# Layer d (conformer convolution): draining of pending convolution work against the four PSUM accumulators, and depth of the pool-tap buffers

A Trainium2 kernel in Tile, reviewed for correctness before it was run.

## The reference

~~~python
import jax, jax.numpy as jnp
from jax import lax
import numpy as np
D_MODEL = 1024
BATCH = 1
SEQ = 256
DEPTH = 4
DEC_BATCH = 1
DEC_SEQ = 64
PAST_LEN = 512
CHUNK = 64
N_META = 16
N_MIXERS = 4
EXPAND = 2
E_WIDTH = EXPAND * D_MODEL
EPS = 1e-6
A_HEADS = 16
A_DK = E_WIDTH // A_HEADS
A_DV = E_WIDTH // A_HEADS
A_BLOCK = 16
B_WIDTH = E_WIDTH
B_BLOCKS = 8
B_BS = B_WIDTH // B_BLOCKS
B_CONV = 4
B_C = 8.0
C_HEADS = 16
C_NOPE = 128
C_ROPE = 64
C_V = E_WIDTH // C_HEADS
C_Q_LORA = 512
C_KV_LORA = 256
C_SCALE = (C_NOPE + C_ROPE) ** -0.5
ROPE_BASE = 10000.0
Q_BLOCK = 128
PAD_CHUNK = 2 ** 30
D_WIDTH = E_WIDTH
D_CONV = 31
NL_A = (DEPTH + 3) // 4
NL_B = (DEPTH + 2) // 4
NL_C = (DEPTH + 1) // 4
NL_D = DEPTH // 4
kernel_name = "hybrid_streaming_encoder_step"
F32 = jnp.float32
def rmsnorm(x, g):
    xf = x.astype(F32)
    y = xf * lax.rsqrt(jnp.mean(xf * xf, axis=-1, keepdims=True) + EPS)
    return (y * g.astype(F32)).astype(x.dtype)
def layernorm(x, g, b):
    xf = x.astype(F32)
    mu = jnp.mean(xf, axis=-1, keepdims=True)
    xc = xf - mu
    var = jnp.mean(xc * xc, axis=-1, keepdims=True)
    return (xc * lax.rsqrt(var + EPS) * g.astype(F32) + b.astype(F32)).astype(x.dtype)
def causal_dwconv(x_ext, w, b):
    c = x_ext.shape[-1]
    out = lax.conv_general_dilated(x_ext, w[:, None, :].astype(x_ext.dtype), window_strides=(1,),
                                   padding="VALID", dimension_numbers=("NWC", "WIO", "NWC"),
                                   feature_group_count=c)
    return out + b.astype(x_ext.dtype)
def rope_tables(pos):
    inv = 1.0 / (ROPE_BASE ** (jnp.arange(0, C_ROPE, 2, dtype=F32) / C_ROPE))
    ang = pos.astype(F32)[:, None] * inv[None, :]
    return jnp.cos(ang), jnp.sin(ang)
def apply_rope(x, cos, sin):
    xf = x.astype(F32)
    x1, x2 = jnp.split(xf, 2, axis=-1)
    return jnp.concatenate([x1 * cos - x2 * sin, x1 * sin + x2 * cos], axis=-1).astype(x.dtype)
def hgrn2_recurrence(q, k, lf, v, s0):
    bsz, t = q.shape[:2]
    nb = -(-t // A_BLOCK)
    pad = nb * A_BLOCK - t
    def blocks(z):
        z = jnp.pad(z, ((0, 0), (0, pad), (0, 0), (0, 0)))
        z = z.reshape(bsz, nb, A_BLOCK, A_HEADS, z.shape[-1])
        return jnp.transpose(z, (1, 0, 3, 2, 4))
    tri = jnp.tril(jnp.ones((A_BLOCK, A_BLOCK), dtype=bool))
    def step(s, inp):
        qb, kb, lfb, vb = inp
        cum = jnp.cumsum(lfb, axis=2)
        qt = qb * jnp.exp(cum)
        kt = kb * jnp.exp(-cum)
        att = jnp.where(tri, jnp.einsum("bhld,bhmd->bhlm", qt, kt), 0.0)
        o = jnp.einsum("bhld,bhdv->bhlv", qt, s) + jnp.einsum("bhlm,bhmv->bhlv", att, vb)
        last = cum[:, :, -1:, :]
        s_new = jnp.exp(last[:, :, 0, :])[..., None] * s + jnp.einsum("bhmd,bhmv->bhdv", kb * jnp.exp(last - cum), vb)
        return s_new, o
    s_fin, o = lax.scan(step, s0, (blocks(q), blocks(k), blocks(lf), blocks(v)))
    o = jnp.transpose(o, (1, 0, 3, 2, 4)).reshape(bsz, nb * A_BLOCK, A_HEADS, A_DV)[:, :t]
    return o, s_fin
def hgrn2_mixer(u, w_in, lb, norm_g, w_out, s0):
    bsz, t, _ = u.shape
    q, f, i, g = jnp.split(u @ w_in, 4, axis=-1)
    lb = lb.astype(F32)
    fg = lb + (1.0 - lb) * jax.nn.sigmoid(f.astype(F32))
    heads = lambda z: z.reshape(bsz, t, A_HEADS, -1)
    o, s_fin = hgrn2_recurrence(heads(jax.nn.silu(q.astype(F32))), heads(1.0 - fg), heads(jnp.log(fg)),
                                heads(i.astype(F32)), s0.astype(F32))
    o = rmsnorm(o, norm_g).reshape(bsz, t, E_WIDTH).astype(u.dtype)
    y = (o * jax.nn.silu(g)) @ w_out
    return y, s_fin.astype(u.dtype)
def rglru_mixer(u, w_in, conv_w, conv_b, wa, ba, wx, bx, lam, w_out, h0, buf, reset_first):
    bsz, t, _ = u.shape
    xb, gb = jnp.split(u @ w_in, 2, axis=-1)
    ext = jnp.concatenate([buf.astype(xb.dtype), xb], axis=1)
    new_buf = ext[:, -(B_CONV - 1):]
    xc = causal_dwconv(ext, conv_w, conv_b)
    xblk = xc.reshape(bsz, t, B_BLOCKS, B_BS)
    r = jax.nn.sigmoid((jnp.einsum("btnc,ncd->btnd", xblk, wa).reshape(bsz, t, B_WIDTH) + ba).astype(F32))
    ig = jax.nn.sigmoid((jnp.einsum("btnc,ncd->btnd", xblk, wx).reshape(bsz, t, B_WIDTH) + bx).astype(F32))
    log_a = -B_C * r * jax.nn.softplus(-lam.astype(F32))
    a = jnp.exp(log_a)
    mult = jnp.sqrt(-jnp.expm1(2.0 * log_a))
    if reset_first:
        mult = mult.at[:, 0].set(1.0)
    bterm = mult * ig * xc.astype(F32)
    bterm = bterm.at[:, 0].add(a[:, 0] * h0.astype(F32))
    def combine(left, right):
        al, bl = left
        ar, br = right
        return al * ar, ar * bl + br
    _, h = lax.associative_scan(combine, (a, bterm), axis=1)
    y = (h.astype(u.dtype) * jax.nn.silu(gb)) @ w_out
    return y, h[:, -1].astype(u.dtype), new_buf
def mla_mixer(u, w_in, q_norm, kv_norm, w_uq, w_uk, w_uv, w_out, cache_c, cache_pe, pos, q_chunk, k_chunk_cache):
    bsz, t, _ = u.shape
    i1 = C_Q_LORA
    i2 = i1 + C_KV_LORA
    i3 = i2 + C_ROPE
    q_lat, kv_lat, k_pe, g = jnp.split(u @ w_in, [i1, i2, i3], axis=-1)
    q = (rmsnorm(q_lat, q_norm) @ w_uq).reshape(bsz, t, C_HEADS, C_NOPE + C_ROPE)
    cos, sin = rope_tables(pos)
    q_nope = q[..., :C_NOPE]
    q_pe = apply_rope(q[..., C_NOPE:], cos[:, None, :], sin[:, None, :])
    c_kv = rmsnorm(kv_lat, kv_norm)
    k_pe = apply_rope(k_pe, cos, sin)
    keys_c = jnp.concatenate([cache_c.astype(c_kv.dtype), c_kv], axis=1)
    keys_pe = jnp.concatenate([cache_pe.astype(k_pe.dtype), k_pe], axis=1)
    k_chunk = jnp.concatenate([k_chunk_cache, q_chunk])
    w_uk_h = w_uk.reshape(C_KV_LORA, C_HEADS, C_NOPE)
    w_uv_h = w_uv.reshape(C_KV_LORA, C_HEADS, C_V)
    nq = -(-t // Q_BLOCK)
    pad = nq * Q_BLOCK - t
    def blocks(z):
        z = jnp.pad(z, ((0, 0), (0, pad), (0, 0), (0, 0)))
        return jnp.moveaxis(z.reshape(bsz, nq, Q_BLOCK, C_HEADS, z.shape[-1]), 1, 0)
    qc = jnp.pad(q_chunk, (0, pad), constant_values=PAD_CHUNK).reshape(nq, Q_BLOCK)
    def attend(args):
        qn, qp, qcb = args
        q_abs = jnp.einsum("bqhn,lhn->bqhl", qn, w_uk_h)
        s = (jnp.einsum("bqhl,bkl->bhqk", q_abs, keys_c, preferred_element_type=F32)
             + jnp.einsum("bqhr,bkr->bhqk", qp, keys_pe, preferred_element_type=F32)) * C_SCALE
        mask = k_chunk[None, :] <= qcb[:, None]
        p = jax.nn.softmax(jnp.where(mask, s, -jnp.inf), axis=-1).astype(keys_c.dtype)
        o_lat = jnp.einsum("bhqk,bkl->bqhl", p, keys_c)
        return jnp.einsum("bqhl,lhv->bqhv", o_lat, w_uv_h)
    o = lax.map(attend, (blocks(q_nope), blocks(q_pe), qc))
    o = jnp.moveaxis(o, 0, 1).reshape(bsz, nq * Q_BLOCK, C_HEADS * C_V)[:, :t]
    y = (o * jax.nn.silu(g)) @ w_out
    return y, c_kv, k_pe
def conformer_mixer(u, w_in, conv_w, conv_b, ln_g, ln_b, w_out, buf):
    a, b, g = jnp.split(u @ w_in, 3, axis=-1)
    v = a * jax.nn.sigmoid(b)
    ext = jnp.concatenate([buf.astype(v.dtype), v], axis=1)
    new_buf = ext[:, -(D_CONV - 1):]
    c = causal_dwconv(ext, conv_w, conv_b)
    c = jax.nn.silu(layernorm(c, ln_g, ln_b))
    y = (c * jax.nn.silu(g)) @ w_out
    return y, new_buf
def trunk(x, pos, q_chunk, k_chunk_cache, reset_first, st, p, lb):
    new = {"hgrn": [], "rg_h": [], "rg_conv": [], "mla_c": [], "mla_pe": [], "conf": []}
    for layer in range(DEPTH):
        kind, j = layer % N_MIXERS, layer // N_MIXERS
        u = rmsnorm(x, p["norm_pre"][layer])
        if kind == 0:
            y, s = hgrn2_mixer(u, p["a_w_in"][j], lb[j], p["a_norm_g"][j], p["a_w_out"][j], st["hgrn"][j])
            new["hgrn"].append(s)
        elif kind == 1:
            y, h, buf = rglru_mixer(u, p["b_w_in"][j], p["b_conv_w"][j], p["b_conv_b"][j], p["b_wa"][j],
                                    p["b_ba"][j], p["b_wx"][j], p["b_bx"][j], p["b_lambda"][j], p["b_w_out"][j],
                                    st["rg_h"][j], st["rg_conv"][j], reset_first)
            new["rg_h"].append(h)
            new["rg_conv"].append(buf)
        elif kind == 2:
            y, c, pe = mla_mixer(u, p["c_w_in"][j], p["c_q_norm"][j], p["c_kv_norm"][j], p["c_w_uq"][j],
                                 p["c_w_uk"][j], p["c_w_uv"][j], p["c_w_out"][j], st["mla_c"][j], st["mla_pe"][j],
                                 pos, q_chunk, k_chunk_cache)
            new["mla_c"].append(c)
            new["mla_pe"].append(pe)
        else:
            y, buf = conformer_mixer(u, p["d_w_in"][j], p["d_conv_w"][j], p["d_conv_b"][j], p["d_ln_g"][j],
                                     p["d_ln_b"][j], p["d_w_out"][j], st["conf"][j])
            new["conf"].append(buf)
        x = x + rmsnorm(y, p["norm_post"][layer])
    return x, new
def setup_inputs(seed: int = 0) -> dict:
    key = jax.random.key(seed)
    ks = iter(list(jax.random.split(key, 48)))
    def nrm(shape, scale):
        return jax.random.normal(next(ks), shape, F32) * scale
    def gain(shape):
        return 1.0 + nrm(shape, 0.05)
    u_lam = jax.random.uniform(next(ks), (NL_B, B_WIDTH), F32, minval=0.9, maxval=0.999)
    s_lam = u_lam ** (1.0 / B_C)
    b_lambda = jnp.log(s_lam) - jnp.log1p(-s_lam)
    return {
        "x_prompt": nrm((BATCH, SEQ, D_MODEL), 1.0),
        "x_sample": nrm((DEC_BATCH, DEC_SEQ, D_MODEL), 1.0),
        "state_hgrn": nrm((NL_A, DEC_BATCH, A_HEADS, A_DK, A_DV), 0.3),
        "state_rglru_h": nrm((NL_B, DEC_BATCH, B_WIDTH), 0.5),
        "state_rglru_conv": nrm((NL_B, DEC_BATCH, B_CONV - 1, B_WIDTH), 1.0),
        "cache_mla_latent": nrm((NL_C, DEC_BATCH, N_META + PAST_LEN, C_KV_LORA), 1.0),
        "cache_mla_rope": nrm((NL_C, DEC_BATCH, N_META + PAST_LEN, C_ROPE), 1.0),
        "state_conformer_conv": nrm((NL_D, DEC_BATCH, D_CONV - 1, D_WIDTH), 0.5),
        "meta_tokens": nrm((N_META, D_MODEL), 1.0),
        "norm_pre": gain((DEPTH, D_MODEL)),
        "norm_post": gain((DEPTH, D_MODEL)),
        "a_w_in": nrm((NL_A, D_MODEL, 4 * E_WIDTH), D_MODEL ** -0.5),
        "a_lb_logits": nrm((NL_A + 1, A_HEADS * A_DK), 0.5),
        "a_norm_g": gain((NL_A, A_DV)),
        "a_w_out": nrm((NL_A, E_WIDTH, D_MODEL), E_WIDTH ** -0.5),
        "b_w_in": nrm((NL_B, D_MODEL, 2 * B_WIDTH), D_MODEL ** -0.5),
        "b_conv_w": nrm((NL_B, B_CONV, B_WIDTH), B_CONV ** -0.5),
        "b_conv_b": nrm((NL_B, B_WIDTH), 0.01),
        "b_wa": nrm((NL_B, B_BLOCKS, B_BS, B_BS), B_BS ** -0.5),
        "b_ba": nrm((NL_B, B_WIDTH), 0.01),
        "b_wx": nrm((NL_B, B_BLOCKS, B_BS, B_BS), B_BS ** -0.5),
        "b_bx": nrm((NL_B, B_WIDTH), 0.01),
        "b_lambda": b_lambda,
        "b_w_out": nrm((NL_B, B_WIDTH, D_MODEL), B_WIDTH ** -0.5),
        "c_w_in": nrm((NL_C, D_MODEL, C_Q_LORA + C_KV_LORA + C_ROPE + C_HEADS * C_V), D_MODEL ** -0.5),
        "c_q_norm": gain((NL_C, C_Q_LORA)),
        "c_kv_norm": gain((NL_C, C_KV_LORA)),
        "c_w_uq": nrm((NL_C, C_Q_LORA, C_HEADS * (C_NOPE + C_ROPE)), C_Q_LORA ** -0.5),
        "c_w_uk": nrm((NL_C, C_KV_LORA, C_HEADS * C_NOPE), C_KV_LORA ** -0.5),
        "c_w_uv": nrm((NL_C, C_KV_LORA, C_HEADS * C_V), C_KV_LORA ** -0.5),
        "c_w_out": nrm((NL_C, C_HEADS * C_V, D_MODEL), (C_HEADS * C_V) ** -0.5),
        "d_w_in": nrm((NL_D, D_MODEL, 3 * D_WIDTH), D_MODEL ** -0.5),
        "d_conv_w": nrm((NL_D, D_CONV, D_WIDTH), D_CONV ** -0.5),
        "d_conv_b": nrm((NL_D, D_WIDTH), 0.01),
        "d_ln_g": gain((NL_D, D_WIDTH)),
        "d_ln_b": nrm((NL_D, D_WIDTH), 0.01),
        "d_w_out": nrm((NL_D, D_WIDTH, D_MODEL), D_WIDTH ** -0.5),
    }
def reference(x_prompt, x_sample, state_hgrn, state_rglru_h, state_rglru_conv, cache_mla_latent, cache_mla_rope,
              state_conformer_conv, meta_tokens, norm_pre, norm_post, a_w_in, a_lb_logits, a_norm_g, a_w_out,
              b_w_in, b_conv_w, b_conv_b, b_wa, b_ba, b_wx, b_bx, b_lambda, b_w_out,
              c_w_in, c_q_norm, c_kv_norm, c_w_uq, c_w_uk, c_w_uv, c_w_out,
              d_w_in, d_conv_w, d_conv_b, d_ln_g, d_ln_b, d_w_out):
    p = {"norm_pre": norm_pre, "norm_post": norm_post,
         "a_w_in": a_w_in, "a_norm_g": a_norm_g, "a_w_out": a_w_out,
         "b_w_in": b_w_in, "b_conv_w": b_conv_w, "b_conv_b": b_conv_b, "b_wa": b_wa, "b_ba": b_ba,
         "b_wx": b_wx, "b_bx": b_bx, "b_lambda": b_lambda, "b_w_out": b_w_out,
         "c_w_in": c_w_in, "c_q_norm": c_q_norm, "c_kv_norm": c_kv_norm, "c_w_uq": c_w_uq,
         "c_w_uk": c_w_uk, "c_w_uv": c_w_uv, "c_w_out": c_w_out,
         "d_w_in": d_w_in, "d_conv_w": d_conv_w, "d_conv_b": d_conv_b, "d_ln_g": d_ln_g, "d_ln_b": d_ln_b,
         "d_w_out": d_w_out}
    lb = jnp.cumsum(jax.nn.softmax(a_lb_logits.astype(F32), axis=0), axis=0)
    bp, dt = x_prompt.shape[0], x_prompt.dtype
    t_p = N_META + x_prompt.shape[1]
    xp = jnp.concatenate([jnp.broadcast_to(meta_tokens.astype(dt)[None], (bp, N_META, D_MODEL)), x_prompt], axis=1)
    pos_p = jnp.arange(t_p, dtype=jnp.int32)
    qc_p = jnp.concatenate([jnp.full((N_META,), -1, jnp.int32),
                            jnp.arange(x_prompt.shape[1], dtype=jnp.int32) // CHUNK])
    st_p = {"hgrn": [jnp.zeros((bp, A_HEADS, A_DK, A_DV), dt) for _ in range(NL_A)],
            "rg_h": [jnp.zeros((bp, B_WIDTH), dt) for _ in range(NL_B)],
            "rg_conv": [jnp.zeros((bp, B_CONV - 1, B_WIDTH), dt) for _ in range(NL_B)],
            "mla_c": [jnp.zeros((bp, 0, C_KV_LORA), dt) for _ in range(NL_C)],
            "mla_pe": [jnp.zeros((bp, 0, C_ROPE), dt) for _ in range(NL_C)],
            "conf": [jnp.zeros((bp, D_CONV - 1, D_WIDTH), dt) for _ in range(NL_D)]}
    yp, newp = trunk(xp, pos_p, qc_p, jnp.zeros((0,), jnp.int32), True, st_p, p, lb)
    past = cache_mla_latent.shape[2] - N_META
    t_s = x_sample.shape[1]
    pos_s = N_META + past + jnp.arange(t_s, dtype=jnp.int32)
    qc_s = jnp.full((t_s,), past // CHUNK, jnp.int32)
    kcc_s = jnp.concatenate([jnp.full((N_META,), -1, jnp.int32), jnp.arange(past, dtype=jnp.int32) // CHUNK])
    st_s = {"hgrn": [state_hgrn[j] for j in range(NL_A)],
            "rg_h": [state_rglru_h[j] for j in range(NL_B)],
            "rg_conv": [state_rglru_conv[j] for j in range(NL_B)],
            "mla_c": [cache_mla_latent[j] for j in range(NL_C)],
            "mla_pe": [cache_mla_rope[j] for j in range(NL_C)],
            "conf": [state_conformer_conv[j] for j in range(NL_D)]}
    ys, news = trunk(x_sample, pos_s, qc_s, kcc_s, False, st_s, p, lb)
    return (yp[:, N_META:], ys,
            jnp.stack(newp["hgrn"]), jnp.stack(news["hgrn"]),
            jnp.stack(newp["rg_h"]), jnp.stack(news["rg_h"]),
            jnp.stack(newp["rg_conv"]), jnp.stack(news["rg_conv"]),
            jnp.stack(newp["mla_c"]), jnp.stack(news["mla_c"]),
            jnp.stack(newp["mla_pe"]), jnp.stack(news["mla_pe"]),
            jnp.stack(newp["conf"]), jnp.stack(news["conf"]))
_drawn_inputs = setup_inputs
def setup_inputs(seed=0):
    import zlib
    import numpy as np
    out = dict(_drawn_inputs(seed))
    spreads = {}
    factors = {'b_ba': 25.839, 'b_bx': 8.0, 'd_conv_b': 6.625, 'd_ln_b': 8.0}
    for name, (base, spread) in spreads.items():
        noise = np.random.default_rng([zlib.crc32(name.encode()), seed]).standard_normal(out[name].shape)
        drawn = base * np.exp(spread * noise) if base else spread * noise
        out[name] = __import__('jax').numpy.asarray(drawn.astype(out[name].dtype))
    for name, factor in factors.items():
        out[name] = (out[name] * factor).astype(out[name].dtype)
    return out
~~~

## The kernel before

This version deadlocked:

~~~text
DeadlockException: Deadlock detected!
Tile cv_13073 (needed by I-13074, InstMatmult from kernel.py::260) is waiting for a slot of tag 'cv' (without tag= or offset=, a tile's tag is its name) of pool 'd_cv' (bufs=4); all of that tag's slots are held by cv_12550, cv_12731, cv_12885, cv_13028.
Tile wraw_13376 (needed by I-13377, InstDMACopy from kernel.py::194) is waiting for a slot of tag 'wraw' (without tag= or offset=, a tile's tag is its name) of pool 'wstage' (bufs=3); all of that tag's slots are held by wraw_13007, wraw_13170, wraw_13329.
If the tiles on a line above must be live at the same time, raise bufs= for their tag or give some of them another tag.
  line 1342, in kernel: build(nc, arrays)
  line 1331, in build: with tile.TileContext(nc) as tc, ExitStack() as ctx:
~~~

Parts that the change does not touch are left out, as marked.

~~~python
import math
from contextlib import ExitStack
import numpy as np
import concourse.bacc as bacc
import concourse.bass as bass
import concourse.tile as tile
from concourse import mybir
F32 = mybir.dt.float32
F32R = mybir.dt.float32r
I32 = mybir.dt.int32
AF = mybir.ActivationFunctionType
OP = mybir.AluOpType
AX = mybir.AxisListType.X
PSUM = bass.MemoryType.PSUM
D = 1024
E = 2048
NS = 64
NP = 272
NT = NS + NP
NMETA = 16
NCACHE = 528
KD = D // 128
KE = E // 128
EPS = 1e-6
C_SCALE = 192.0 ** -0.5
DTAP = 31
PE_TAPS = 8
PE_TAPS_END = 16
POOL_TAPS = 6
LN_SET = "natural_log_exp_and_others"
MPAR = {"a": 2, "b": 4, "c": 2, "d": 4}
VEC = {}
# ... lines 33 to 38 left out
NVEC = _n
# ... lines 40 to 43 left out
def layer_groups(layer):
# ... lines 45 to 48 left out
    elif layer == "b":
        for n in range(8):
# ... lines 51 to 53 left out
            if n < 6:
                g += [("bg", 2 * n, 1024), ("bg", 2 * n + 1, 1024)]
        g += [("bg", j, 1024) for j in (12, 13, 14)] + [("bw", 7, 1024), ("bg", 15, 1024)]
    elif layer == "c":
        g += [("cq", i, 1024) for i in range(4)] + [("ck", i, 1024) for i in range(2)] + [("cp", 0, 1024)]
# ... lines 59 to 62 left out
        for p in range(8):
            g += cg()
            g += [("cun", p + 1, 1024), ("cup", p + 1, 512)] if p < 7 else cg()
            if p % 2 and p < 7:
                g += [("cuk", (p + 1) // 2, 1024), ("cuv", (p + 1) // 2, 1024)]
            elif p in (0, 2, 4):
# ... lines 69 to 81 left out
def group_array(name, i, w):
    if name in ("aq", "af", "ai", "ag"):
        return _kxm(w["a_w_in"][0], 2048 * "qfig".index(name[1]) + 128 * i, 128)
    if name in ("bx", "bg"):
        return _kxm(w["b_w_in"][0], (0 if name == "bx" else 2048) + 128 * i, 128)
    if name == "bw":
# ... lines 88 to 162 left out
OUTS = {"y": (128, KD, NT), "hg": (2, 128, 16, 128), "rh": (128, 2, 16), "rc": (128, 2, 16, 3), "lat": (128, 2, NT),
# ... lines 164 to 177 left out
class Weights:
    STAGE, SPLIT = 3, 5
    def __init__(self, tc, ctx, dram, groups):
# ... lines 181 to 184 left out
        self.stage = ctx.enter_context(tc.tile_pool(name="wstage", bufs=self.STAGE))
        self.split = ctx.enter_context(tc.tile_pool(name="wsplit", bufs=self.SPLIT))
        self.raw, self.parts = {}, {}
        self.nd = self.ns = self.cur = 0
    def dma(self, limit):
        while self.nd < min(limit, len(self.groups)):
            i = self.nd
            n = self.groups[i][2]
            t = self.stage.tile([128, 1024], F32, name="wraw")
# ... lines 194 to 200 left out
    def step(self, lead=SPLIT - 2):
        i = self.ns
        if i < len(self.groups) and i <= self.cur + lead:
            self.dma(i + 1)
            n = self.groups[i][2]
            hi = self.split.tile([128, 1024], F32R, name="whi")
            lo = self.split.tile([128, 1024], F32R, name="wlo")
# ... lines 208 to 219 left out
    def get(self, name, idx):
        i = self.cur
        assert self.groups[i][:2] == (name, idx), (self.groups[i], name, idx)
        while self.ns <= i:
            self.step()
        self.second(i)
        self.cur += 1
        return self.parts.pop(i)
class Trunk:
    def __init__(self, tc, ctx, d, layers):
# ... lines 230 to 232 left out
        c = self.const = ctx.enter_context(tc.tile_pool(name="const", bufs=1))
        self.x = c.tile([128, KD, NT], F32, name="x")
        self.vec = c.tile([128, NVEC], F32, name="vec")
        self.ident = c.tile([128, 128], F32, name="ident")
        self.ones = c.tile([128, 128], F32, name="ones")
        self.eps = c.tile([128, 1], F32, name="eps")
        self.uh = c.tile([128, KD, NT], F32R, name="uh")
        self.ul = c.tile([128, KD, NT], F32R, name="ul")
        self.nrm = ctx.enter_context(tc.tile_pool(name="nrm", bufs=2))
# ... lines 242 to 255 left out
    def pool(self, st, name, bufs, space=None):
        kw = {} if space is None else {"space": space}
        return st.enter_context(self.tc.tile_pool(name=name, bufs=bufs, reuse_waits="tile", **kw))
# ... lines 259 to 281 left out
    def rstd(self, ss, n, pool=None, name="rstd"):
        l = self.nrm.tile([128, NT], F32, name="lnss", bufs=1)
        r = (pool or self.nrm).tile([128, NT], F32, name=name)
# ... lines 285 to 287 left out
    def og_alloc(self, pool):
        self.oh = pool.tile([128, KE, NT], F32R, name="oh")
        self.ol = pool.tile([128, KE, NT], F32R, name="ol")
    def first_norm(self):
# ... lines 292 to 294 left out
        ss = hp.tile([128, 512], F32, name="hss")
        nc.scalar.preload_act_table_set(LN_SET)
        for k in range(KD):
            sq = self.nrm.tile([128, NT], F32, name="sq")
# ... lines 299 to 306 left out
    def first_tiles(self, i, r, upd):
        names = [g[:2] for g in layer_groups("abcd"[i])[:4]]
        hp = self.pool(self.head, "head4", 1, PSUM)
        accs = [hp.tile([128, 512], F32, name=f"hacc{j}") for j in range(4)]
# ... lines 311 to 313 left out
        for k in range(KD):
            u = self.nrm.tile([128, NT], F32, name="u32")
# ... lines 316 to 332 left out
    def outproj(self, i, layer, ready, close):
        nc, mp = self.nc, MPAR[layer]
        V, A, G = self.V, self.A, self.G
# ... lines 336 to 351 left out
        with ExitStack() as st:
            bp = self.pool(st, "bnd", 1)
            yg = bp.tile([128, KD, NT], F32, name="yg")
            sums = {n: bp.tile([128, NT], F32, name="sum" + n) for n in ("s" if last else "spqx")}
# ... lines 356 to 361 left out
            def new(n, m):
                return sums[n] if m == 0 else bp.tile([128, NT], F32, name="sq" + n)
# ... lines 364 to 386 left out
            S = {n: ps.tile([128, 512], F32, name="S" + n)[:, :NT] for n in "sqpx"}
            if last:
                S = {"s": S["s"]}
            pa = self.pool(pst, "bnd_a", 4, PSUM)
            todo = list(range(8))
            for m in range(mp, 8):
                acc = pa.tile([128, 512], F32, name="bacc")
                for g in range(2):
# ... lines 395 to 400 left out
                    self.w.tick()
                    if not last and todo:
                        xsq(todo.pop(0))
                    if m == 7 and g == 0:
                        if not last:
                            while todo:
                                xsq(todo.pop(0))
                            self.mm(S["x"], self.ones, sums["x"], True, False)
# ... lines 409 to 417 left out
            if not last:
                t = bp.tile([128, NT], F32, name="sst")
# ... lines 420 to 424 left out
            def upd(k):
                t = bp.tile([128, NT], F32, name="xt")
# ... lines 427 to 436 left out
    def layer_a(self, i):
        nc, tc, V, A, G = self.nc, self.tc, self.V, self.A, self.G
        with ExitStack() as st0:
# ... lines 440 to 445 left out
            def psum_pools(ps):
                pacc = self.pool(ps, "a_acc", 2, PSUM)
                pp["p"] = self.pool(ps, "a_p", 2, PSUM)
                self.acc = lambda: pacc.tile([128, 512], F32, name="acc")
            self.psum_pools = psum_pools
            bank = lambda n: pp["p"].tile([128, 512], F32, name=n)
            scan = cp.tile([128, 704], F32, name="scan")
            tri = cp.tile([128, 128], I32, name="tri")
            nc.scalar.dma_start(scan, self.d["k_scan"])
            nc.scalar.dma_start(tri, self.d["k_tri"])
            c0, c1, n1 = (cp.tile([128, 16], F32, name=n) for n in ("c0", "c1", "n1"))
            mx, e0, e1 = (cp.tile([128, 16], F32, name=n) for n in ("lmx", "e0", "e1"))
# ... lines 458 to 468 left out
            th = cp.tile([128, 704], F32, name="th")
            sq = cp.tile([128, 704], F32, name="sqq")
            vv = cp.tile([128, 800], F32, name="vv")
            kc = cp.tile([128, 800], F32, name="kc")
            ats = [cp.tile([128, NT], F32, name=f"ats{j}") for j in range(2)]
# ... lines 474 to 481 left out
            U = {}
# ... lines 483 to 488 left out
            def g_log(u):
                nc.scalar.preload_act_table_set(LN_SET)
                lf = w1.tile([128, 704], F32, name="lf")
# ... lines 492 to 495 left out
                kk = w1.tile([128, 704], F32, name="kk")
# ... lines 497 to 501 left out
            def g_scan(u):
                s = U[u]
                lf = s["lf"]
                cum = w1.tile([128, 704], F32, name="cum")
# ... lines 506 to 509 left out
                ek = w1.tile([128, 704], F32, name="ek")
                M = wk.tile([128, 2, 11], F32, name="M")
# ... lines 512 to 515 left out
            def g_small(u):
                s = U[u]
                M = s["M"]
                R, Dd, q2, k2, qf, kf = (wk.tile([128, 2, 11], F32, name=n) for n in ("R", "Dd", "q2", "k2", "qf", "kf"))
                pd = wk.tile([128, 2, 5], F32, name="pd")
                dc = wk.tile([128, 2], F32, name="dc")
# ... lines 522 to 538 left out
            def g_q(u):
# ... lines 540 to 543 left out
                qc = wk.tile([128, 704], F32, name="qc")
                scaled(bl(kc), bl(kt), s["kf"])
                s.update(qt=qt, kt=kt, qc=qc)
            def g_k(u):
                s = U[u]
                qt, kt = s["qt"], s["kt"]
                q3, k3 = (w1.tile([128, 2, 5, 32], F32, name=n) for n in ("q3", "k3"))
                scaled(k3, bl(kt)[:, :, 0:10:2], pr(s["R"], 0))
                scaled(q3, bl(qt)[:, :, 1:10:2], pr(s["M"], 1))
                q6, k6 = (w1.tile([128, 2, 2, 64], F32, name=n) for n in ("q6", "k6"))
# ... lines 554 to 559 left out
            CH = ((0, 64), (64, 128), (192, 128), (320, 16))
            def tr(u, t, z, name):
# ... lines 562 to 564 left out
                o = w1.tile([128, 4, 128], F32, name=f"{name}{t}")
# ... lines 566 to 588 left out
            def upd(u, t):
# ... lines 590 to 594 left out
                sc = w1.tile([128, 2, 128], F32, name=f"sc{t}")
# ... lines 596 to 603 left out
            def out(u, t):
# ... lines 605 to 612 left out
                q = wk.tile([128, NT], F32, name="osq")
                A.activation(q, o[:, :NT], AF.Square)
                s["o", t], s["osq", t] = o, q
            def fin(u, t):
# ... lines 617 to 621 left out
                n = w1.tile([128, NT], F32, name="on")
# ... lines 623 to 634 left out
            for u in range(8):
                sg = wk.tile([128, 2, NT], F32, name="sg")
                s0 = wk.tile([128, 2, 128], F32, name="s0")
                nc.sync.dma_start(s0, self.d["hs"][:, 2 * u:2 * u + 2])
                U[u] = {"sg": sg, "s0": s0, "sf": wk.tile([128, 2, 2, 128], F32, name="sf")}
# ... lines 640 to 657 left out
            def ready(k):
                if todo and (k % 2 == 0 or k >= 14):
                    todo.pop(0)()
                while todo and k >= 14:
                    todo.pop(0)()
            self.outproj(i, "a", ready, st.close)
    def layer_b(self, i):
        nc, tc, V, A, G = self.nc, self.tc, self.V, self.A, self.G
        T = 340
        with ExitStack() as st0:
# ... lines 668 to 673 left out
            def psum_pools(ps):
                pacc = self.pool(ps, "b_acc", 4, PSUM)
                pp["g"] = self.pool(ps, "b_gate", 4, PSUM)
                self.acc = lambda: pacc.tile([128, 512], F32, name="acc")
            self.psum_pools = psum_pools
            bh = cp.tile([128, 16, 3], F32, name="bh")
            nc.scalar.dma_start(bh, self.d["bh"])
            rc = cp.tile([128, 2, 16, 3], F32, name="rc")
            rh = cp.tile([128, 2, 16], F32, name="rh")
            ext = [cp.tile([128, 2, T + 4], F32, name=f"ext{j}") for j in range(2)]
# ... lines 684 to 686 left out
            sp4, sn4, ha, hx, t0 = (cp.tile([128, 16], F32, name=n) for n in ("sp4", "sn4", "ha", "hx", "spt"))
# ... lines 688 to 698 left out
            U = {}
            def conv(n, t):
                e = ext[n % 2]
                if t == 0:
                    U[n]["xc"] = wk.tile([128, 2, T], F32, name="xc")
# ... lines 704 to 711 left out
            def conv_split(n):
                xh = wk.tile([128, 2, T], F32R, name="xh")
                xl = wk.tile([128, 2, T], F32R, name="xl")
                self.split(xh, xl, U[n]["xc"])
                U[n].update(xh=xh, xl=xl)
            def gate(n):
# ... lines 718 to 721 left out
                tr, ti = (w1.tile([128, 2, T], F32, name=z) for z in ("tr", "ti"))
                for o, b, g in ((tr, ha, 0), (ti, hx, 1)):
                    for t in range(2):
                        a = pp["g"].tile([128, 512], F32, name="gacc")[:, :T]
# ... lines 726 to 731 left out
            def decay(n):
                s = U[n]
                av, tz, w = (w1.tile([128, 2, T], F32, name=z) for z in ("av", "tz", "w"))
# ... lines 735 to 751 left out
            def recur(n):
                s = U[n]
                h = w1.tile([128, 2, T], F32, name="h")
# ... lines 755 to 758 left out
                og = w1.tile([128, 2, NT], F32, name="og")
# ... lines 760 to 763 left out
            def gtile(n, t):
                if t == 0:
                    U[n]["sg"] = wk.tile([128, 2, NT], F32, name="sgb", bufs=3)
                a = self.in_tile("bg", 2 * n + t)
                tg = w1.tile([128, NT], F32, name="tg")
                A.activation(tg, a, AF.Tanh, scale=0.5)
# ... lines 770 to 802 left out
            def ready(k):
                if steps and (k % 2 == 0 or k >= 12):
                    steps.pop(0)()
                while steps and k >= 14:
                    steps.pop(0)()
            nc.sync.dma_start(self.d["rc"], rc)
# ... lines 809 to 812 left out
    def layer_c(self, i):
        nc, tc, V, A, G = self.nc, self.tc, self.V, self.A, self.G
        NK = NCACHE + NS
        with ExitStack() as st:
            keep = self.pool(st, "c_keep", 1)
            sg = keep.tile([128, KE, NT], F32, name="sg")
# ... lines 819 to 822 left out
            def psum_pools(ps):
                pacc = self.pool(ps, "c_acc", 2, PSUM)
                pp["p"] = self.pool(ps, "c_p1", 1, PSUM)
                self.acc = lambda: pacc.tile([128, 512], F32, name="acc")
            self.psum_pools = psum_pools
            bank = lambda n: pp["p"].tile([128, 512], F32, name=n)
# ... lines 829 to 831 left out
            rp = cp.tile([128, 2, NT], F32, name="rp")
            pm = cp.tile([128, 2, 64], F32, name="pm")
            keyt = cp.tile([128, 2, NK], F32, name="keyt")
            keyk = cp.tile([128, 5, 256], F32, name="keyk")
            kps = cp.tile([128, NK], F32, name="kps")
# ... lines 837 to 845 left out
            def rope(out, ps):
                t = self.nrm.tile([128, NT], F32, name="u32")
# ... lines 848 to 851 left out
            def gtile(n):
                a = self.in_tile("cg", n)
                t = self.nrm.tile([128, NT], F32, name="sq")
                A.activation(t, a, AF.Tanh, scale=0.5)
                V.scalar_tensor_tensor(sg[:, n], t, 1.0, a, op0=OP.add, op1=OP.mult)
            qr = wt.tile([128, 4, NT], F32, name="qr")
            kr = wt.tile([128, 2, NT], F32, name="kvr")
            qsq = wt.tile([128, NT], F32, name="qsq")
            ksq = wt.tile([128, NT], F32, name="ksq")
            for name, z, sq, n in (("cq", qr, qsq, 4), ("ck", kr, ksq, 2)):
                for j in range(n):
                    a = self.in_tile(name, j)
                    A.activation(z[:, j], a, AF.Copy)
                    q = sq if j == 0 else self.nrm.tile([128, NT], F32, name="sq")
# ... lines 866 to 868 left out
            kpe = cp.tile([128, NT], F32, name="kpe")
# ... lines 870 to 876 left out
            qh = cp.tile([128, 4, NT], F32R, name="qh")
            ql = cp.tile([128, 4, NT], F32R, name="ql")
            ckv = cp.tile([128, 2, NT], F32, name="ckv")
            kvh = cp.tile([128, 2, NP], F32R, name="kvh")
            kvl = cp.tile([128, 2, NP], F32R, name="kvl")
# ... lines 882 to 894 left out
            kp = cp.tile([128, 2, NP], F32, name="kp")
# ... lines 896 to 907 left out
            for t in range(2):
                z = tm.tile([128, 432], F32, name=f"Pp{t}")
                G.memset(z, 0.0)
                mx = tm.tile([128, 3], F32, name=f"mx{t}")
                sm = tm.tile([128, 3], F32, name=f"sm{t}")
# ... lines 913 to 916 left out
            def load_pair(p):
                uk = wk.tile([128, 2, 256], F32, name="ukt")
                uv = wk.tile([128, 2, 256], F32, name="uv")
# ... lines 920 to 924 left out
            def queries(p, part):
                if part == 0:
                    load_pair(p)
                    hi, lo = self.w.get("cun", p)
                    qn = wk.tile([128, 2, NT], F32, name="qn")
# ... lines 930 to 936 left out
                for t in range(n):
# ... lines 938 to 944 left out
                    else:
                        qp = wk.tile([128, NT], F32, name="qp")
                        rope(qp, a)
                        qs = wk.tile([128, 2, 64], F32, name="qs")
                        V.tensor_tensor(qs, qp[:, :NS].unsqueeze(1).to_broadcast([128, 2, 64]), pm, op=OP.mult)
                        Q[p].update(qp=qp, qs=qs)
            def keys(qd):
# ... lines 952 to 954 left out
                kn = wk.tile([128, 4, NP], F32, name="kn")
# ... lines 956 to 963 left out
            def values(qd):
# ... lines 965 to 967 left out
                vt = wk.tile([128, 3, 512], F32, name="vt")
# ... lines 969 to 976 left out
            def s_qabs(p):
# ... lines 978 to 982 left out
                q = tm.tile([128, 2, 128], F32, name="qabs")
                A.activation(q.rearrange("p a b -> p (a b)"), a[:, :256], AF.Copy)
                Q[p]["qa"] = q
            def s_score(p):
                s = pp["p"].tile([128, 2, 512], F32, name="ss")
# ... lines 988 to 993 left out
                m2 = tm.tile([128, 2], F32, name="smx")
                mx = tm.tile([128, 1], F32, name="smx1")
                sm = tm.tile([128, 1], F32, name="ssm")
                P = tm.tile([128, NK], F32, name="Ps")
                V.tensor_reduce(m2, s[:, :, :296], axis=AX, op=OP.max)
                V.tensor_reduce(mx, m2, axis=AX, op=OP.max)
                V.tensor_scalar(mx, mx, -C_SCALE, None, op0=OP.mult)
                A.activation(P.rearrange("p (a b) -> p a b", a=2), s[:, :, :296], AF.Exp, scale=C_SCALE, bias=mx, accum_out=sm)
                V.reciprocal(sm, sm)
                V.tensor_scalar(P, P, sm, None, op0=OP.mult)
                Q[p]["P"] = P
            def s_tr(p):
                P = Q[p]["P"]
                a, b = bank("pt"), misc()
                for j in range(4):
                    self.PE.transpose(a[:, 128 * j:128 * j + 128], P[:, 128 * j:128 * j + 128], self.ident)
                self.PE.transpose(b[:80, :128], P[:, 512:], self.ident)
                pt = tm.tile([128, 5, 128], F32, name="spt")
                A.activation(pt[:, :4].rearrange("p a b -> p (a b)"), a, AF.Copy)
                V.tensor_copy(pt[:80, 4], b[:80, :128])
                Q[p]["pt"] = pt
            def s_olat(p):
                pt = Q[p]["pt"]
                a = misc()
                for l in range(2):
                    for j in range(5):
                        w = 128 if j < 4 else 80
                        self.mm(a[:, 128 * l:128 * l + 128], keyk[:w, j, 128 * l:128 * l + 128], pt[:w, j], j == 0, j == 4)
                o = tm.tile([128, 2, 128], F32, name="olat")
                A.activation(o.rearrange("p a b -> p (a b)"), a[:, :256], AF.Copy)
                Q[p]["ol"] = o
            def s_out(p):
                uv, o = pairw[p][1], Q[p]["ol"]
                a = misc()
                for t in range(2):
                    for l in range(2):
                        self.mm(a[:, 64 * t:64 * t + 64], uv[:, l, 128 * t:128 * t + 128], o[:, l, 64 * t:64 * t + 64], l == 0, l == 1)
                z = sg[:, 2 * p:2 * p + 2, :NS]
                V.scalar_tensor_tensor(z, a[:, :128].rearrange("p (a b) -> p a b", a=2), 0.5, z, op0=OP.mult, op1=OP.mult)
            QT = ((0, 16, 416, 16), (16, 128, 0, 144), (144, 128, 144, 272))
            def p_score(p, t):
                s = bank("sp")
                kn = quadw[p // 2][0][:, 2 * (p % 2) + t]
                qn, qp = Q[p]["qn"][:, t, NS:], Q[p]["qp"][:, NS:]
                for q0, nq, c, nk in QT:
                    self.mm(s[:nq, c:c + nk], qn[:, q0:q0 + nq], kn[:, :nk], True, False)
                    self.mm(s[:nq, c:c + nk], qp[:, q0:q0 + nq], kp[:, t, :nk], False, True)
                H[p, t] = s
            def p_soft(p, t):
                s = H.pop((p, t))
                P, mx, sm = Pp[t]
                parts = ((0, 64, 0, 80, 0), (64, 128, 0, 144, 0), (0, 64, 144, 208, 1), (64, 128, 144, 272, 1), (0, 16, 416, 16, 2))
                for r0, r1, c, n, j in parts:
                    V.tensor_reduce(mx[r0:r1, j:j + 1], s[r0:r1, c:c + n], axis=AX, op=OP.max)
                V.tensor_scalar(mx, mx, -C_SCALE, None, op0=OP.mult)
                for r0, r1, c, n, j in parts:
                    A.activation(P[r0:r1, c:c + n], s[r0:r1, c:c + n], AF.Exp, scale=C_SCALE, bias=mx[r0:r1, j:j + 1],
                                 accum_out=sm[r0:r1, j:j + 1])
                rs = tm.tile([128, 3], F32, name="rs")
                V.reciprocal(rs, sm)
                V.tensor_scalar(P[:, :144], P[:, :144], rs[:, 0:1], None, op0=OP.mult)
                V.tensor_scalar(P[:, 144:416], P[:, 144:416], rs[:, 1:2], None, op0=OP.mult)
                V.tensor_scalar(P[:16, 416:], P[:16, 416:], rs[:16, 2:3], None, op0=OP.mult)
            def p_tr(p, t):
                P = Pp[t][0]
                a, b = bank("pt"), misc()
                tr = self.PE.transpose
                tr(a[:, 0:128], P[:, 16:144], self.ident)
                tr(a[:, 128:256], P[:, 160:288], self.ident)
                tr(a[:, 256:384], P[:, 288:416], self.ident)
                tr(b[:16, 0:16], P[:16, 416:432], self.ident[:16, :16])
                tr(b[:16, 16:144], P[:, 0:16], self.ident)
                tr(b[:16, 144:272], P[:, 144:160], self.ident)
                pt = tm.tile([128, 384], F32, name="ppt")
                pm_ = tm.tile([16, NP], F32, name="ppm")
                A.activation(pt, a[:, :384], AF.Copy)
                V.tensor_copy(pm_, b[:16, :NP])
                H[p, t] = (pt, pm_)
            def p_out(p, t):
                pt, pm_ = H.pop((p, t))
                vt = quadw[p // 2][1]
                z = slice(128 * (2 * (p % 2) + t), 128 * (2 * (p % 2) + t) + 128)
                o = bank("o")
                self.mm(o[:, :NP], vt[:16, 0, z], pm_, True, False)
                self.mm(o[:, 16:NP], vt[:, 1, z], pt[:, :256], False, False)
                self.mm(o[:, 144:NP], vt[:, 2, z], pt[:, 256:], False, True)
                h = 2 * p + t
                V.scalar_tensor_tensor(sg[:, h, NS:], o[:, :NP], 0.5, sg[:, h, NS:], op0=OP.mult, op1=OP.mult)
            queries(0, 0)
            queries(0, 1)
            keys(0)
            values(0)
            ng = iter(range(4, 16))
            for p in range(8):
                s_qabs(p)
                if p:
                    p_tr(p - 1, 1)
                gtile(next(ng))
                s_score(p)
                if p:
                    p_out(p - 1, 1)
                if p < 7:
                    queries(p + 1, 0)
                else:
                    gtile(next(ng))
                p_score(p, 0)
                s_tr(p)
                p_soft(p, 0)
                if p < 7:
                    queries(p + 1, 1)
                s_olat(p)
                p_score(p, 1)
                p_tr(p, 0)
                p_soft(p, 1)
                if p in (0, 2, 4):
                    gtile(next(ng))
                elif p in (1, 3, 5):
                    keys((p + 1) // 2)
                s_out(p)
                p_out(p, 0)
                if p % 2 and p < 7:
                    values((p + 1) // 2)
            p_tr(7, 1)
            p_out(7, 1)
            st3.close()
            stb.close()
            self.og_alloc(self.pool(st, "og", 1))
            def ready(k):
                for j in ((0, 1, 2) if k == 0 else (k + 2,)):
                    if j < KE:
                        self.split(self.oh[:, j], self.ol[:, j], sg[:, j])
            self.outproj(i, "c", ready, lambda: None)
    def layer_d(self, i):
        nc, tc, V, A, G = self.nc, self.tc, self.V, self.A, self.G
        T = 366
        with ExitStack() as st:
            cp = self.pool(st, "d_keep", 1)
            stw = ExitStack()
            ep = self.pool(stw, "d_const", 1)
            wk = self.pool(stw, "d_work", 2)
            w3 = self.pool(stw, "d_work3", 3)
            w4 = self.pool(stw, "d_work4", 4)
            pp = {}
            def psum_pools(ps):
                pacc = self.pool(ps, "d_acc", 4, PSUM)
                pp["c"] = self.pool(ps, "d_cv", 4, PSUM)
                self.acc = lambda: pacc.tile([128, 512], F32, name="acc")
            self.psum_pools = psum_pools
            NPT, NGT = PE_TAPS, POOL_TAPS
            dh = ep.tile([128, 16, 30], F32, name="dh")
            nc.scalar.dma_start(dh, self.d["dh"])
            G.tensor_scalar(dh, dh, 2.0, None, op0=OP.mult)
            cc = ep.tile([128, 2, 16, 30], F32, name="cc")
            NX = 7
            npe = lambda j: PE_TAPS_END if j >= 14 else NPT
            NPM = max(NPT, PE_TAPS_END)
            ext = [ep.tile([128, 396], F32, name=f"dext{j}") for j in range(NX)]
            for e in ext:
                G.memset(e[:, 94:124], 0.0)
            dw = ep.tile([128, DTAP * 16], F32, name="dw")
            V.tensor_scalar(dw, self.col("dcw", 0, DTAP * 16), 0.5, None, op0=OP.mult)
            wh = ep.tile([128, NPM * 16], F32R, name="dwh")
            wl = ep.tile([128, NPM * 16], F32, name="dwl")
            A.activation(wh, dw[:, :NPM * 16], AF.Copy)
            V.tensor_tensor(wl, dw[:, :NPM * 16], wh.bitcast(F32), op=OP.subtract)
            onesE = cp.tile([128, 128], F32, name="onesE")
            V.memset(onesE, 1.0 / E)
            call = cp.tile([128, KE, NT], F32, name="call")
            sg = cp.tile([128, KE, NT], F32, name="dsg")
            s1 = cp.tile([128, NT], F32, name="s1")
            s2 = cp.tile([128, NT], F32, name="s2")
            cv, bg, ag, late = {}, [], [], []
            def tap(n, j):
                return dw[:, 16 * n + j:16 * n + j + 1]
            def diags(j, n0):
                h = wk.tile([128, NPT, 128], F32R, name="dgh")
                l = wk.tile([128, NPT, 128], F32R, name="dgl")
                for n in range(NPT):
                    c = slice(16 * (n0 + n) + j, 16 * (n0 + n) + j + 1)
                    A.activation(h[:, n], self.ident, AF.Copy, scale=wh[:, c].bitcast(F32))
                    A.activation(l[:, n], self.ident, AF.Copy, scale=wl[:, c])
                    yield
                cv[j, "dg", n0] = h, l
            def pool_taps(j):
                for n in range(npe(j), npe(j) + NGT):
                    conv_pool(j, n)
                    yield
                cv[j, "pd"] = True
            def conv_pe(j):
                eh, el = cv.pop((j, "e"))
                c = cv[j] = pp["c"].tile([128, 512], F32, name="cv")
                for n0 in range(0, npe(j), NPT):
                    while (j, "dg", n0) not in cv:
                        pump_act(1)
                    h, l = cv.pop((j, "dg", n0))
                    for n in range(NPT):
                        z = slice(n0 + n, n0 + n + T)
                        self.mm3(c[:, :T], h[:, n], l[:, n], eh[:, z], el[:, z], n0 + n == 0, n0 + n == npe(j) - 1)
            def conv_pool(j, n):
                e = ext[j % NX]
                if n == npe(j):
                    p = cv[j, "p"] = w4.tile([128, T], F32, name="gp")
                    A.activation(p, e[:, n:n + T], AF.Copy, scale=tap(n, j))
                else:
                    q = w3.tile([128, T], F32, name="gq")
                    A.activation(q, e[:, n:n + T], AF.Copy, scale=tap(n, j))
                    G.tensor_tensor(cv[j, "p"], cv[j, "p"], q, op=OP.add)
            def conv_dve(js):
                for n in range(npe(js[0]) + NGT, DTAP):
                    for j in js:
                        c = cv[j]
                        V.scalar_tensor_tensor(c[:, :T], ext[j % NX][:, n:n + T], tap(n, j), c[:, :T], op0=OP.mult, op1=OP.add)
                        yield
                for j in js:
                    c = cv[j]
                    while (j, "pd") not in cv:
                        pump_act(1)
                    V.tensor_tensor(c[:, :T], c[:, :T], cv.pop((j, "p")), op=OP.add)
                    yield
                    late.append(lambda j=j, c=c: finish(j, c))
            def finish(j, c):
                b = self.col("dcb", j)
                A.activation(call[:, j, :NS], c[:, :NS], AF.Identity, bias=b)
                A.activation(call[:, j, NS:], c[:, 94:T], AF.Identity, bias=b)
                q = s2 if j == 0 else self.nrm.tile([128, NT], F32, name="sq")
                A.activation(q, call[:, j], AF.Square)
                if j == 0:
                    G.tensor_copy(s1, call[:, 0])
                elif j < 15:
                    G.tensor_tensor(s1, s1, call[:, j], op=OP.add)
                    G.tensor_tensor(s2, s2, q, op=OP.add)
                else:
                    cv["q15"] = q
            def pump_act(n):
                while n and ag:
                    try:
                        next(ag[0])
                        n -= 1
                    except StopIteration:
                        ag.pop(0)
            def pump(n, na=3):
                while late:
                    late.pop(0)()
                pump_act(na)
                while n and bg:
                    try:
                        next(bg[0])
                        n -= 1
                    except StopIteration:
                        bg.pop(0)
            def gtile(j):
                A.activation(sg[:, j], self.in_tile("dg", j), AF.Silu)
            for j in range(16):
                e = ext[j % NX]
                if j >= 5 and j % 2:
                    while len(bg) > 1:
                        pump(1)
                t = wk.tile([128, NT], F32, name="sig")
                b = self.in_tile("db", j)
                A.activation(t, b, AF.Tanh, scale=0.5)
                pump(5)
                a = self.in_tile("da", j)
                G.tensor_copy(e[:, 0:30], dh[:, j])
                pump(5)
                V.scalar_tensor_tensor(e[:, 124:396], t[:, NS:], 1.0, a[:, NS:], op0=OP.add, op1=OP.mult)
                V.scalar_tensor_tensor(e[:, 30:94], t[:, :NS], 1.0, a[:, :NS], op0=OP.add, op1=OP.mult)
                eh = w3.tile([128, 396], F32R, name="eh")
                el = w3.tile([128, 396], F32R, name="el")
                A.activation(eh, e, AF.Copy)
                cv[j, "e"] = eh, el
                for n0 in range(0, npe(j), NPT):
                    ag.append(diags(j, n0))
                ag.append(pool_taps(j))
                if j >= 2:
                    conv_pe(j - 2)
                    if j % 2:
                        bg.append(conv_dve((j - 3, j - 2)))
                pump(3)
                V.tensor_tensor(el, e, eh.bitcast(F32), op=OP.subtract)
                pump(2)
                G.tensor_scalar(cc[:, 0, j], e[:, 64:94], 0.5, None, op0=OP.mult)
                G.tensor_scalar(cc[:, 1, j], e[:, 366:396], 0.5, None, op0=OP.mult)
                if 3 <= j < 13:
                    gtile(j - 3)
                    pump(5)
            conv_pe(14)
            pump(8)
            gtile(10)
            pump(5)
            conv_pe(15)
            bg.append(conv_dve((14, 15)))
            pump(8)
            for j in (11, 12, 13):
                gtile(j)
                pump(9 if j < 13 else 1000)
            pump(0)
            nc.sync.dma_start(self.d["cc"], cc)
            mu, m2 = (pp["c"].tile([128, 512], F32, name="cv")[:, :NT] for _ in range(2))
            self.mm(mu, onesE, s1, True, False)
            self.mm(m2, onesE, s2, True, False)
            self.mm(mu, onesE, call[:, 15], False, True)
            self.mm(m2, onesE, cv["q15"], False, True)
            gtile(14)
            nc.scalar.preload_act_table_set(LN_SET)
            var = self.nrm.tile([128, NT], F32, name="sq")
            A.activation(var, mu, AF.Square)
            V.tensor_tensor(var, m2, var, op=OP.subtract)
            A.activation(var, var, AF.Ln, bias=self.eps)
            A.activation(m2, var, AF.Exp, scale=-0.5)
            stw.close()
            self.og_alloc(self.pool(st, "og", 1))
            tpool = self.pool(st, "d_t", 5)
            T1 = {}
            def norm(k):
                t = T1[k] = tpool.tile([128, NT], F32, name="dt")
                V.tensor_tensor(t, call[:, k], mu, op=OP.subtract)
                V.tensor_tensor(t, t, m2, op=OP.mult)
                A.activation(t, t, AF.Silu, scale=self.col("dlg", k), bias=self.col("dlb", k))
            def ready(k, ahead=0):
                for j in (range(4) if k < 0 else (k + 4,)):
                    if j < KE:
                        norm(j)
                for j in (range(3) if k < 0 else (k + 3,)):
                    if j < KE:
                        G.tensor_tensor(T1[j], T1[j], sg[:, j], op=OP.mult)
                for j in (range(2) if k < 0 else (k + 2,)):
                    if j < KE:
                        self.split(self.oh[:, j], self.ol[:, j], T1.pop(j))
            ready(-1)
            gtile(15)
            self.outproj(i, "d", ready, lambda: None)
def build(nc, arrays, layers="abcd"):
    d = {}
    for n, a in arrays.items():
        d[n] = nc.dram_tensor(f"in_{n}_dram", a.shape, mybir.dt.from_np(a.dtype), kind="ExternalInput").ap()
    for n, s in OUTS.items():
        d[n] = nc.dram_tensor(f"out_{n}_dram", s, F32, kind="ExternalOutput").ap()
    with tile.TileContext(nc) as tc, ExitStack() as ctx:
        t = Trunk(tc, ctx, d, layers)
        ctx.enter_context(tc.manual_schedule())
        t.start()
        t.first_tiles("abcd".index(layers[0]), t.first_norm(), lambda k: None)
        for l in layers:
            getattr(t, "layer_" + l)("abcd".index(l))
def kernel(**inputs):
    from concourse.bass_utils import run_bass_kernel_spmd
    nc = bacc.Bacc("TRN2", target_bir_lowering=False, num_devices=1)
    arrays = pack({k: np.asarray(v) for k, v in inputs.items()}, "abcd")
    build(nc, arrays)
    r = run_bass_kernel_spmd(nc, [{f"in_{k}_dram": v for k, v in arrays.items()}], core_ids=[0]).results[0]
    return unpack({k: r[f"out_{k}_dram"] for k in OUTS})
~~~

## The change

The conformer layer spreads each 31-tap depthwise convolution over the tensor, scalar/pool and vector engines, with the tensor and vector engines' partial sums in four PSUM `cv` banks and deferred work held in the lists `bg`, `ag` and `late`. The change moves the drain of old vector work to the start of every even trip, just before a new pair of channel tiles begins claiming banks. It adds the same drain before `conv_pe(14)`, so that tiles 10 and 11 give up a bank before tile 14 needs one. The pool-tap accumulators `gp` go from four to six buffers so the scalar and pool engines can run further ahead.

~~~diff
--- before.py
+++ after.py
@@ -1131,9 +1131,9 @@
             stw = ExitStack()
             ep = self.pool(stw, "d_const", 1)
             wk = self.pool(stw, "d_work", 2)
             w3 = self.pool(stw, "d_work3", 3)
-            w4 = self.pool(stw, "d_work4", 4)
+            w4 = self.pool(stw, "d_work4", 6)
             pp = {}
             def psum_pools(ps):
                 pacc = self.pool(ps, "d_acc", 4, PSUM)
                 pp["c"] = self.pool(ps, "d_cv", 4, PSUM)
@@ -1244,9 +1244,9 @@
             def gtile(j):
                 A.activation(sg[:, j], self.in_tile("dg", j), AF.Silu)
             for j in range(16):
                 e = ext[j % NX]
-                if j >= 5 and j % 2:
+                if j % 2 == 0:
                     while len(bg) > 1:
                         pump(1)
                 t = wk.tile([128, NT], F32, name="sig")
                 b = self.in_tile("db", j)
@@ -1275,8 +1275,10 @@
                 G.tensor_scalar(cc[:, 1, j], e[:, 366:396], 0.5, None, op0=OP.mult)
                 if 3 <= j < 13:
                     gtile(j - 3)
                     pump(5)
+            while len(bg) > 1:
+                pump(1)
             conv_pe(14)
             pump(8)
             gtile(10)
             pump(5)
~~~

## The check

The check is the build for the chip, then a run in the instruction-level simulator with its race detector on. The run must end, and the outputs must be finite and agree with the reference within bounds. The ways it can end:

A. it passes
B. a data race: two accesses to the same memory (SBUF, PSUM or DRAM) that nothing orders, a PSUM bank conflict among them
C. a semaphore race: a wait that different increments can meet, or an increment or clear that is not ordered with a wait and can change what the wait sees
D. deadlock or hang: instructions wait on each other for ever, whether the build finds the cycle, the simulator stops, or the run times out
E. NaN or inf turns up in an output or on the way
F. wrong values: finite, but they differ from the reference by more than the check allows
G. a read of memory that was never written or still holds another tile's data, or an access out of bounds
H. the build refuses the kernel: no space, an operand or instruction that the hardware rules do not allow, or a check of the builder such as low-precision accumulation
I. the chip stops the program with an error

## The review, before the run

**`cv` banks (4 slots), the reported deadlock.** PE writes a slot in `conv_pe`, V adds in `conv_dve`, and ACT's `finish` reads it last. A pair with `npe` = 8 takes 17·2 + 2 = 36 yields. The 37th `next` appends the second `finish` and stops.

Pair (10,11) is appended at j=13. It gets 3+2 there, 15 at j=14 and 5+5+3+2 at j=15, which makes 35.

The ids in the message confirm this trace. From `cv_13028` to `cv_13073` there are 24 matmuls, 9 from `pump(3)`, 1 for `el`, 8 from `pump(2)` and 2 G ops, so the next id is 13073. The old version therefore stuck at `conv_pe(14)` with tiles 10–13 held.

**The new drain.**
- The first `pump(1)` takes yield 36, which queues `finish(10)` and emits tile 11's add.
- The second `pump(1)` flushes `finish(10)`, then queues `finish(11)`, pops the pair and takes one step of (12,13). The loop ends.
- `finish(11)` is still in `late`. At `conv_pe(14)` tiles 11, 12 and 13 are held and tile 10's bank is free.
- `pump(8)` then flushes `finish(11)`, so `conv_pe(15)` finds tile 11's bank.

This leaves no spare bank, but it suffices. It would fail only if yields 36 and 37 fell inside one earlier pump, which would leave both finishes queued and skip the loop. The count of 35 rules that out.

**Earlier trips.** Each pair gets 40 steps of pumping up to j=13, and `bg` has length at most 1 at every even j. The moved check never fires and emission there is unchanged. Tiles 8 and 9 are finished at j=13, after `conv_pe(11)` takes the fourth bank. Safe.

**`mu`, `m2`.** `pump(1000)` ends all vector work and `pump(0)` flushes `finish(14)` and `finish(15)`. All four banks are free by then.

**`ext` reuse (`NX = 7`).** Pair (m, m+1) is overwritten from j=m+7. The check at j=m+6 guarantees it is exhausted, and the `pd` wait covers its pool taps. Safe.

**`dgh`/`dgl` (2 slots).** `diags(14, 8)` starts in the second pump of j=15, before `conv_pe(13)` is emitted, so ACT waits there for PE. PE has only `conv_pe(13)` next, with its operands and bank ready, so there is no cycle. The old build passed this point too. The diagonals of tile 15 start after `conv_pe(14)` is emitted, and two sets fit in two slots.

**`gp`, `gq`, `eh`/`el`.** At most about four `gp` tiles are live against six slots. `gq` is consumed at once by G. `eh` holds 13, 14 and 15 in three slots. Safe.

**`wraw`.** The second line of the old report is the weight stream backed up behind PE. The order of `get` calls has not changed.

**`q15` in tag `sq` (2 slots).** `q15` and `var` fit.

**SBUF space.** `gp` grows by about 2.9 KB per partition. Constants, norm and weight pools come to about 99 KB, `d_keep` to 46 KB and the working pools to 63 KB. That is about 208,200 bytes with `vec` estimated. The Trainium skill's SBUF page gives about 208 KiB (212,992 bytes) usable. The later phase (`og`, `d_t`, `bnd`) needs as much or more and is unchanged.

**PSUM space.** 4 + 4 banks, unchanged.

**Accumulation.** Each `cv` tile is a whole bank with one start and one stop, so no other group's start clears it.

**Numerics.** Tap ranges split as 0–7/8–13/14–30, and 0–15/16–21/22–30 for the last two tiles. `wh` has 256 columns, which covers 16 taps. The factor 2 in `ext` meets 0.5 in `dw` and `cc`. The change alters no values and no tap's engine.

**Races.** Tile derives the semaphores; the changed code adds none by hand.

Least trust: the exit of the new loop before `conv_pe(14)`, with `finish(11)` still queued and exactly one bank free.

A 87%, B 1%, C 1%, D 5%, E 0.5%, F 2%, G 0.5%, H 2.5%, I 0.5%

Forecast: A.

## The result

The version passed the check.

## Why

**What the earlier run pins down.** The old build stopped with `cv_13073` waiting and `cv_12550`, `cv_12731`, `cv_12885` and `cv_13028` holding all four `cv` slots. Suppose `mm3` emits three matmuls (its body is left out). Then from tile 13's bank in trip j=15 there follow 24 matmuls, 9 instructions from `pump(3)`, 1 for `el`, 8 from `pump(2)` and 2 on G. These use ids up to 13072, so 13073 is the bank of `conv_pe(14)`, and the holders are tiles 10 to 13.

**Why the old order closed a cycle.** By step count, pair (10,11) had taken 35 of its 36 yields. In code order came:
- first `conv_pe(14)`, which needs tile 10's bank;
- then `pump(8)`, which queues `finish(10)` in `late` without emitting it;
- then `gtile(10)`, whose Silu on ACT reads a product PE makes after `conv_pe(14)`;
- then `pump(5)`, which emits `finish(10)`.

So PE waits for `finish(10)`, which is behind that Silu on ACT, which waits for PE. This assumes each engine keeps code order under `tc.manual_schedule()`. The report names the slots, not the Silu. The `wraw` line fits weights backing up behind a stopped PE, and the passing run agrees.

**What the change does.** `while len(bg) > 1: pump(1)` before `conv_pe(14)` runs two pumps. The first takes yield 36 and queues `finish(10)`. The second opens with `while late: late.pop(0)()`, which puts `finish(10)` on ACT ahead of `gtile(10)`. Tile 10's bank can then be freed for tile 14. `finish(11)` is emitted at the head of `pump(8)`, also before `gtile(10)`, and frees the bank for tile 15.

**The moved check emits nothing.** `bg` holds at most one pair at the top of every trip, even or odd. By count, only the added loop alters the emitted order.

**The tightest place: `dgh`/`dgl`, two slots.** Each `pump(1)` runs three ACT steps before its vector step. Counting 14 ACT steps per tile and 22 for tile 14, step 212 ends trip j=15. The loop runs steps 213 to 218, which are exactly the six pool taps of tile 14. Step 219 would start `diags(15, 0)`, while both slots belong to tile 14 until `conv_pe(14)`. It closes a cycle when it is emitted ahead of `finish(10)`, which goes out here between steps 215 and 216.

Had the pair entered the loop with 33 yields (say `pump(2)` turned into `pump(0)` in that trip), step 219 would come in the third pump and `finish(10)` only in the fourth. ACT would then wait for `conv_pe(14)`, and `conv_pe(14)` for `finish(10)` behind it. That variant was not run.

**`gp`, now six slots.** In trip j=12 the last pump starts the pool taps of tile 12 (ACT step 177), while pair (8,9) has taken 25 yields. Tiles 8 to 12 are then live: five. With four slots ACT needed there the slot that V's add of tile 8 frees, an add emitted later in code, and the old build got past it. Six slots remove that dependence.

**`ext`.** Tile 8's buffer is rewritten by tile 15 in trip j=15. Pair (8,9) is exhausted in trip j=13, so every tap is emitted before the overwrite.

**What the evidence does not settle.** No run separates the added loop from the deeper `gp`. By the count, the loop alone removes the reported wait, and four `gp` slots would still suffice at the drain. SBUF space was only estimated; the build accepted it. The tools' margins on values are not shown.

## On a chip

The pass covers the order of instructions and the values of the simulator's model; no chip run is shown. The Trainium skill's "ScalarE: Activation LUTs" page says the chip evaluates functions from tables fitted to per-function error budgets, with `exp` measured up to 165 ULP off; no measurement of Tanh, Silu, Ln and Exp here on silicon is shown.

## The review in hindsight

The forecast was right. The deciding step was the count of 35 yields for pair (10,11), checked against the ids in the report. From it the review followed the two pumps of the new loop and found tile 10's bank free before `conv_pe(14)`.

Two statements do not hold up, and one link is missing.
- "At most about four `gp` tiles are live against six slots" is a miscount. Even trips such as j=12 reach five, by the ACT step count. Six slots still cover it.
- "It would fail only if yields 36 and 37 fell inside one earlier pump" is doubtful. In that case `pump(8)` flushes `late` first, so both finishes reach ACT before the Silu of `gtile(10)`, and the traced cycle does not form. That case was not run.
- The review never named the Silu of `gtile(10)`, which closes the old cycle. It treated a missing bank at emission time as a deadlock in itself.

On `dgh` it says "The diagonals of tile 15 start after `conv_pe(14)` is emitted", which is true. It gave no count, and the count puts them three ACT steps behind `finish(10)`, the steps of one pump. That was the place deserving the least trust, more than the queued `finish(11)`.

## What to carry to other kernels

When a slot's release is deferred through a queue, find where that release is emitted on its engine, and what stands ahead of it there. A waiter that comes earlier in code is fatal when the release, or anything it must wait for or queue behind, is the waiter or depends on it.
A drain loop that also advances other generators needs every generator counted: here each vector step brought three ACT steps, and those may claim slots of another tag.
Match tile ids in a deadlock report against instruction counts to identify the waiter before judging a fix.
